# A change to a kernel

A Trainium2 kernel in raw Bass. Each change is traced through the code before it is run; then its result is given, and at the end why.

## The inputs

From the reference program:

~~~python
D_MODEL = 1024
BATCH = 1
SEQ = 256
DEPTH = 1
SSD_HEADS = 16
SSD_HEAD_DIM = 64
SSD_INNER = SSD_HEADS * SSD_HEAD_DIM
SSD_GROUPS = 2
SSD_STATE = 128
SSD_CONV = 4
SSD_CHUNK = 128
CONV_CH = SSD_INNER + 2 * SSD_GROUPS * SSD_STATE
SB_HEADS = 8
SB_HEAD_DIM = 64
SB_INNER = SB_HEADS * SB_HEAD_DIM
SB_BLOCK = 128
N_BRANCH = 2
MEM_LEN = 256
XA_HEADS = 4
XA_HEAD_DIM = 128
XA_INNER = XA_HEADS * XA_HEAD_DIM
N_EXPERTS = 32
TOP_K = 4
D_FF = D_MODEL
SWIGLU_LIMIT = 7.0
SWIGLU_ALPHA = 1.702
MOE_BLOCK = 256
EPS = 1e-6
SPLIT_Z = SSD_INNER
SPLIT_XBC = SPLIT_Z + CONV_CH
SPLIT_DT = SPLIT_XBC + SSD_HEADS
SPLIT_Q = SPLIT_DT + SB_INNER
SPLIT_K = SPLIT_Q + SB_INNER
SPLIT_V = SPLIT_K + SB_INNER
N_IN = SPLIT_V + N_BRANCH * D_MODEL
kernel_name = "hybrid_ssd_stickbreak_moe_block"
~~~

The reference program's inputs, by name, type and shape:

~~~text
x: float32 [1, 256, 1024]
mem: float32 [1, 256, 1024]
g_mix: float32 [1, 1024]
w_in: float32 [1, 1024, 6160]
conv_w: float32 [1, 4, 1536]
conv_b: float32 [1, 1536]
dt_bias: float32 [1, 16]
a_log: float32 [1, 16]
d_skip: float32 [1, 16]
g_ssd: float32 [1, 1024]
w_ssd_out: float32 [1, 1024, 1024]
w_sb_out: float32 [1, 512, 1024]
w_out: float32 [1, 1024, 1024]
g_xattn: float32 [1, 1024]
g_mem: float32 [1, 1024]
w_xq: float32 [1, 1024, 512]
w_xkv: float32 [1, 1024, 1024]
w_xo: float32 [1, 512, 1024]
g_moe: float32 [1, 1024]
w_router: float32 [1, 1024, 32]
b_router: float32 [1, 32]
w_gu: float32 [1, 32, 1024, 2048]
b_gu: float32 [1, 32, 2048]
w_down: float32 [1, 32, 1024, 1024]
b_down: float32 [1, 32, 1024]
g_final: float32 [1024]
~~~

## The kernel

This version passes the check below. Parts that the changes do not touch are left out, as marked.

~~~python
from contextlib import ExitStack
import numpy as np
import concourse.bass as bass
from concourse import mybir
F32 = mybir.dt.float32
F32R = mybir.dt.float32r
BF16 = mybir.dt.bfloat16
U32 = mybir.dt.uint32
I32 = mybir.dt.int32
ALU = mybir.AluOpType
ACT = mybir.ActivationFunctionType
AX = mybir.AxisListType
P = 128
D = 1024
T = 256
TB = T // P
KD = D // P
# ... lines 18 to 20 left out
NCB = (D + 2 * GRP * NST) // P
# ... lines 22 to 26 left out
COL_Z, COL_XBC = 0, D
# ... lines 28 to 34 left out
SW = 512
# ... lines 36 to 46 left out
def stripes():
    s = [("xbc", "w_in", COL_XBC + SW * i, KD, "channel", "act") for i in range(3)]
    s += [("q", "w_in", COL_Q, KD, "channel", "act"), ("k", "w_in", COL_K, KD, "channel", "act"),
          ("v", "w_in", COL_V, KD, "token", "act")]
    s += [("z", "w_in", COL_Z + SW * i, KD, "token", "act") for i in range(2)]
    s += [("gate", "w_in", COL_G + SW * i, KD, "token", "act") for i in range(4)]
    for i in range(2):
        s += [("ssd_out", "w_ssd_out", SW * i, KD, "token", "dve"),
              ("sb_out", "w_sb_out", SW * i, SB_IN // P, "token", "dve")]
    s += [("xk", "w_xkv", 0, KD, "channel", "act")]
    s += [("out", "w_out", SW * i, KD, "token", "dve") for i in range(2)]
    s += [("xv", "w_xkv", H_XA * DX, KD, "token", "act")]
    s += [("xq", "w_xq", 0, KD, "channel", "act")]
    s += [("xo", "w_xo", SW * i, H_XA * DX // P, "token", "dve") for i in range(2)]
    return s
STRIPES = stripes()
FIRST = {}
for _n, _s in enumerate(STRIPES):
    FIRST.setdefault(_s[0], _n)
CHUNKS = [(n, c) for n, st in enumerate(STRIPES) for c in range(st[3] // 4)]
CHUNKS.remove((FIRST["xv"], 1))
CHUNKS.insert(CHUNKS.index((FIRST["xq"], 1)) + 1, (FIRST["xv"], 1))
CHUNK_AT = {c: i for i, c in enumerate(CHUNKS)}
FRONT_CH = len(CHUNKS)
EMPTIED = sorted(range(len(STRIPES)), key=lambda n: CHUNK_AT[(n, STRIPES[n][3] // 4 - 1)])
def emptied(n):
    if STRIPES[n][0] == "xbc":
        return "conv", 4 * (n + 1)
    before = EMPTIED[:EMPTIED.index(n) + 1]
    return STRIPES[n][5], sum(STRIPES[i][5] == STRIPES[n][5] and STRIPES[i][0] != "xbc" for i in before)
def products_done(n):
    return CHUNK_AT[(n, STRIPES[n][3] // 4 - 1)] + 1
SPLIT = 3
KT = 4
RING_SPLIT = RING - 2 * SPLIT - 1
LO_DVE = 2
LAST_RAW = FRONT_CH - RING_SPLIT
X_SLOT, HALF_SLOT = RING_SPLIT, RING_SPLIT + 1
def slot(m):
    return m % RING_SPLIT
def filled(m):
    return 16 * sum(slot(i) == slot(m) for i in range(m + 1))
LO_HALF = KT // 2
def lo_tile(m, k):
    if m == 0:
        return ("dve", k + 1) if k < LO_HALF else ("pool", k - LO_HALF + 1)
    if m < LO_DVE:
        return "dve", KT * m - LO_HALF + k + 1
    return "pool", LO_HALF + KT * (m - LO_DVE) + k + 1
def lo_counts(m):
    return dict(lo_tile(m, k) for k in range(KT))
def lo_count(m):
    return lo_tile(m, KT - 1)
def hi_count(m, k):
    return k + 1 if m == 0 else KT + m
def halves_pair(m):
    return (HALF_SLOT + 2 * (m % SPLIT)) // 2
QUADS = 5
RING_QUADS = RING // 4
KV_QUAD, SPARE_QUAD = RING_QUADS, RING_QUADS + 1
QUAD_ORDER = [KV_QUAD, 0, 1, 2, SPARE_QUAD]
STEP_PR = BODY * EXP_PR
assert (LAST_RAW % RING_SPLIT, RING_SPLIT, X_SLOT) == (2, 5, 5)
assert STEP_PR % OLD_PAIRS == 0
assert PAIRS == 2 * QUADS and halves_pair(FRONT_CH - 3) == 3 and halves_pair(FRONT_CH - 1) == 5
DN_PR = EXP_PR - GU_PR
MAIN_PR = NE * EXP_PR
def gu_at(n, c):
    return c if n == 0 else n * EXP_PR - DN_PR + c
def dn_at(n, c):
    return (n + 1) * EXP_PR - DN_PR + GU_PR + c if n < NE - 1 else MAIN_PR - DN_PR + c
ONCE = PAIRS
GATHERED_IN = {3: (0, 2, 4, 6), **{n: (2 * (n % GE),) for n in range(GE, NE - GE)}}
GATHERS_BY = {n: GE + sum(len(GATHERED_IN.get(i, ())) for i in range(n + 1)) for n in range(NE)}
TURNED_IN = 6
BIASED_IN = (29, 30)
FIN_IN = (28, 29)
EARLY = [(0, 3), (1, 0), (1, 1), (0, 2), (0, 0), (1, 2), (1, 3)]
HALVED = 5 * QUADS
SHIFTED = 2 * HALVED
LAST_WHOLE = MAIN_PR // 2 - 11
def home(m):
    return (m - (ONCE < m < SHIFTED)) % PAIRS
def whole(quad):
    return HALVED <= quad <= LAST_WHOLE
def pair_sem(m):
    return home(m) - home(m) % 2 if whole(m // 2) else home(m)
def pair_filled(m):
    if m == ONCE:
        return 16
    return 16 * sum(i != ONCE and pair_sem(i) == pair_sem(m) and not (whole(i // 2) and i % 2)
                    for i in range(m + 1 if not whole(m // 2) else m - m % 2 + 1))
def last_user(m):
# ... lines 140 to 147 stand in the diff
SQUARED = {"x": 1, "y": 5, "mem": 7, "h1": 8, "h2a": 9, "h2b": 10, "final0": 11, "final1": 12}
ROW_MIX, ROW_XATTN, ROW_MEM, ROW_SSD = 0, KD, 2 * KD, 3 * KD
ROW_CW = 4 * KD
ROW_CB = ROW_CW + CONV * NCB
ROW_FIN = ROW_CB + NCB
ROWS = ROW_FIN + KD
def build(nc, x, mem, g_mix, w_in, conv_w, conv_b, dt_bias, a_log, d_skip, g_ssd, w_ssd_out,
          w_sb_out, w_out, g_xattn, g_mem, w_xq, w_xkv, w_xo, g_moe, w_router, b_router,
          w_gu, b_gu, w_down, b_down, g_final, out):
    mats = {"w_in": w_in[0], "w_xkv": w_xkv[0], "w_ssd_out": w_ssd_out[0], "w_sb_out": w_sb_out[0],
            "w_out": w_out[0], "w_xq": w_xq[0], "w_xo": w_xo[0]}
    ctx = ExitStack()
    with ctx:
        def sb(name, shape, dt=F32):
            return ctx.enter_context(nc.sbuf_tensor(name, shape, dt))
        def sem(name):
            return ctx.enter_context(nc.semaphore(name))
        def aligned():
            return -(-nc.sbuf_base // 32) * 32
        aligned_of = {}
        ring_at = aligned()
        ring = sb("ring", [P, RING, CH])
        h_at = aligned()
        h = sb("h", [P, TB, D])
        nT_at = aligned()
        nT = sb("nT", [P, KD, T])
        once = nc.alloc_sbuf_tensor_at("once", [P, 2, CH], F32, offset=h_at)
        xT_hi = nc.alloc_sbuf_tensor_at("xT_hi", [P, KD, T], F32R, offset=ring_at + RING_SPLIT * CH * 4)
        xT_lo = nc.alloc_sbuf_tensor_at("xT_lo", [P, KD, T], F32R, offset=nT_at)
        w_parts = nc.alloc_sbuf_tensor_at("w_parts", [P, SPLIT, 2, CH], F32R, offset=ring_at + HALF_SLOT * CH * 4)
        w_hi, w_lo = w_parts[:, :, 0, :], w_parts[:, :, 1, :]
        xbuf = sb("xbuf", [P, 3072])
        spare_at = aligned()
        spare = sb("spare", [P, 2, CH])
        xcT_at = aligned()
        xcT = sb("xcT", [P, NCB, T])
        aligned_of["qT"] = aligned()
        qT = sb("qT", [P, H_SB // 2, T])
        spare_quad = nc.alloc_sbuf_tensor_at("spare_quad", [P, 4, CH], F32, offset=spare_at)
        aligned_of["xs"] = aligned()
        xs = sb("xs", [P, TB, D])
        kv_at = aligned()
        kv = sb("kv", [P, CH])
        small = sb("small", [P, CH])
        gates_at = aligned()
        gates = sb("gates", [P, TB, 2 * D])
        xn_at = aligned()
        xn = sb("xn", [P, TB, D])
        kv_quad = nc.alloc_sbuf_tensor_at("kv_quad", [P, 4, CH], F32, offset=kv_at)
        aligned_of["scr"] = aligned()
        scr = sb("scr", [P, 4, 512])
        aligned_of["junk"] = aligned()
        junk_t = sb("junk", [P, 2 * TB * TABW])
        pcol = sb("pcol", [P, ROWS])
        ident = sb("ident", [P, P])
        ones = sb("ones", [P, P])
        u_strict = sb("u_strict", [P, P])
        front_tri = sb("front_tri", [P, 4, P])
        nones, u_incl, l_strict, nl_incl = (front_tri[:, i, :] for i in range(4))
        identx = sb("identx", [P, TABW])
        iota_s = sb("iota_s", [P, SLOTS])
        iota_e = sb("iota_e", [P, NE])
        wr = sb("wr", [P, KD, NE])
        gmoe = sb("gmoe", [P, KD])
        head_rows = sb("head_rows", [P, 3, H_SSD])
        brt = sb("brt", [P, NE])
        ss = sb("ss", [P, 16])
        mhalf = sb("mhalf", [P, 4])
        lg = sb("lg", [P, TB, NE])
        top8 = sb("top8", [P, TB, 8])
        idx8 = sb("idx8", [P, TB, 8], U32)
        idxf = sb("idxf", [P, TB, TOPK])
        g4 = sb("g4", [P, TB, TOPK])
        rsm = sb("rsm", [P, 8])
        xas = sb("xas", [P, 3, 2 * H_XA])
        mask = sb("mask", [P, TB, NE], BF16)
        ones_b = sb("ones_b", [P, P], BF16)
        strict_b = sb("strict_b", [P, P], BF16)
        gate_d = sb("gate_d", [P, TB, NE])
        gateT = sb("gateT", [2 * NE, TB, P])
# ... lines 228 to 240 left out
        kT = kv[:, 0:D].rearrange("p (c t) -> p c t", t=T)
        v = kv[:, D:].rearrange("p (b d) -> p b d", b=TB)
        scr2 = small[:, 0:1024].rearrange("p (a b) -> p a b", a=2)
# ... lines 244 to 248 left out
        z = xbuf[:, 0:TB * D].rearrange("p (b d) -> p b d", b=TB)
        xw = xbuf[:, TB * D:TB * D + D]
        merged = z
# ... lines 252 to 259 left out
        gfac = scr2
# ... lines 261 to 266 left out
        prob = xbuf[:, 0:TB * D].rearrange("p (u m) -> p u m", m=T)
# ... lines 268 to 271 left out
        hn_hi = nc.alloc_sbuf_tensor_at("hn_hi", [P, TB, D], F32R, offset=h_at)
        hn_lo = nc.alloc_sbuf_tensor_at("hn_lo", [P, TB, D], F32R, offset=xn_at)
        bdn = xs[:, 0, 0:SW]
# ... lines 275 to 311 left out
        ps = ctx.enter_context(nc.psum_tensor("ps", [P, 8, 512], F32))
# ... lines 313 to 324 left out
        normed, normed_act, sq_dve = sem("normed"), sem("normed_act"), sem("sq_dve")
# ... lines 326 to 331 left out
        stripe_out = {"act": sem("stripe_out_act"), "dve": sem("stripe_out_dve"), "conv": conv_done}
# ... lines 333 to 343 left out
        sb_lg, sb_log, sb_sp, sb_acc, sb_min, sb_w, sb_wm, sb_o, sb_out = map(
            sem, ("sb_lg", "sb_log", "sb_sp", "sb_acc", "sb_min", "sb_w", "sb_wm", "sb_o", "sb_out"))
# ... lines 346 to 365 left out
        def low_part(eng, ops, name, m, tiles=range(KT)):
            eng.wait_ge(slot_full[slot(m)], filled(m))
            for k in tiles:
                eng.wait_ge(hi_ready, hi_count(m, k))
                c = slice(k * SW, (k + 1) * SW)
# ... lines 371 to 376 left out
        def _(sp_):
# ... lines 378 to 396 left out
            def first_free(q):
# ... lines 398 to 409 left out
                elif r == KV_QUAD:
                    sp_.wait_ge(stripe_out["dve"], emptied(FIRST["sb_out"] + 2)[1])
# ... lines 412 to 421 left out
            for m, (n, c) in enumerate(CHUNKS):
# ... lines 423 to 426 left out
                src = mats[mat][c * 4 * P:(c + 1) * 4 * P, col:col + SW]
# ... lines 428 to 446 left out
                if m == CHUNK_AT[(FIRST["xk"], 1)]:
                    sp_.wait_ge(sb_o, 4)
                    for i in range(4):
                        sp_.dma_start(bgu[quadrant(i), :], b_gu[0, :, i * SW:(i + 1) * SW]).then_inc(moe_in, 16)
                if m == CHUNK_AT[(FIRST["xv"], 0)]:
                    sp_.wait_ge(chunk_used, products_done(FIRST["sb_out"] + 2))
# ... lines 453 to 469 left out
            for n in range(2, NE + 1):
# ... lines 471 to 479 left out
                if n == NE - 3:
                    sp_.wait_ge(chunk_used, FRONT_CH + gu_at(NE - GE - 1, GU_PR))
                    for half in range(2):
                        sp_.dma_start(bdn[quadrant(half), :], b_down[0, :, half * SW:(half + 1) * SW]
# ... lines 484 to 514 left out
        def _(pool):
            def root(name, c0, cols, width, dve_sums=0):
# ... lines 517 to 520 left out
                nc.gpsimd.tensor_scalar(s, s, 1.0 / width, EPS, ALU.mult, ALU.add).then_inc(mean_sq, 1)
# ... lines 522 to 540 left out
            root("x", 0, 2, D, 1)
# ... lines 542 to 545 left out
            nc.gpsimd.tensor_tensor(wr[:], wr[:], gmoe[:].unsqueeze(2).broadcast_to([P, KD, NE]),
                                    ALU.mult).then_inc(wr_ready, 1)
# ... lines 548 to 561 left out
            root("y", 4, 4, D // GRP)
            low_part(pool, nc.gpsimd, "pool", 23)
            root("mem", 2, 2, D)
            for m in range(24, 38):
                low_part(pool, nc.gpsimd, "pool", m)
            root("h1", 8, 2, D, 2)
            for m in range(38, FRONT_CH):
                low_part(pool, nc.gpsimd, "pool", m)
            root("h2a", 10, 1, D)
            root("h2b", 11, 1, D)
            pool.wait_ge(hn_hi_ready, 1)
            nc.gpsimd.tensor_tensor(hn_lo[:], hn2[:], hn_hi[:], ALU.subtract).then_inc(hn_lo_ready, 1)
            root("final0", 12, 1, D)
            root("final1", 13, 1, D)
        N_CONST = 5 + 4 + 2 + 4 * 2
        @block.tensor
        def _(pe):
            mm = nc.tensor.matmul
            xT, memT2, sbT2, oT2 = (xT_hi, xT_lo), (mem_hi, mem_lo), (sb_hi, sb_lo), (o_hi, o_lo)
            def stripe(n, src, parts=(0, 1), tr=None, tiles=None, blocks=range(TB)):
                _, _, _, kt, layout, _ = STRIPES[n]
                b0 = 2 * (n % 2)
                if n >= 2 and parts[0] == 0 and blocks[0] == 0:
                    eng, count = emptied(n - 2)
                    pe.wait_ge(stripe_out[eng], count)
# ... lines 587 to 595 left out
            def low_tile(m, k):
                eng, count = lo_tile(m, k)
                pe.wait_ge(lo_ready[eng], count)
            def pairs(m, src):
                hi, lo = (w[:, m % SPLIT, :].rearrange("p (k n) -> p k n", k=4) for w in (w_hi, w_lo))
                return [(hi, src[0]), (lo, src[0]), (hi, src[1])]
            def channel_products(n, src, c, b0, tiles):
                passes = pairs(CHUNK_AT[(n, c)], src)
                if n == 0:
                    first_products(c, b0, passes)
                    return
                for cb in range(4):
                    if n == FIRST["xq"] and c == 1 and cb == 2:
                        i.then_inc(xq_half, 1)
                    for k in range(4):
                        if cb == 0:
                            if tiles is not None:
                                pe.wait_ge(tiles, 4 * c + k + 1)
                            low_tile(CHUNK_AT[(n, c)], k)
                        for q, (w, a) in enumerate(passes):
                            i = mm(ps[:, b0 + cb // 2, (cb % 2) * T:(cb % 2 + 1) * T],
                                   w[:, k, cb * P:(cb + 1) * P], a[:, 4 * c + k, :],
                                   start=(c == 0 and k == 0 and q == 0 and cb % 2 == 0),
                                   stop=(c == 1 and k == 3 and q == len(passes) - 1), skip_group_check=True)
                i.then_inc(chunk_used, 1)
            def first_products(c, b0, passes):
                m = CHUNK_AT[(0, c)]
                for q in (0, 2, 1):
                    w, a = passes[q]
                    for k in range(4):
                        t = 4 * c + k
                        if q == 0:
                            pe.wait_ge(hi_ready, hi_count(m, k))
                            pe.wait_ge(x_hi_dve if t < 2 else x_hi, t + 1 if t < 2 else t - 1)
                        elif q == 2:
                            pe.wait_ge(x_lo, t + 1)
                        else:
                            low_tile(m, k)
                        for cb in range(4):
                            i = mm(ps[:, b0 + cb // 2, (cb % 2) * T:(cb % 2 + 1) * T],
                                   w[:, k, cb * P:(cb + 1) * P], a[:, t, :],
                                   start=(t == 0 and q == 0 and cb % 2 == 0), stop=(t == KD - 1 and q == 1),
                                   skip_group_check=True)
                i.then_inc(chunk_used, 1)
            def head_products(n, b, passes):
                for q, (w, a) in enumerate(passes):
                    if b == 0 and q == 2:
                        pe.wait_ge(xa_olo, 2)
                    for k in range(4):
                        if b == 0 and q == 0:
                            pe.wait_ge(xa_oout, k // 2 + 1)
                        if b == 0 and q == 1:
                            low_tile(CHUNK_AT[(n, 0)], k)
                        elif b == 0 and q == 0:
                            pe.wait_ge(hi_ready, hi_count(CHUNK_AT[(n, 0)], k))
                        i = mm(ps[:, 2 * (n % 2) + b, :], a[:, k, b * P:(b + 1) * P], w[:, k, :],
                               start=(k == 0 and q == 0), stop=(k == 3 and q == 2))
                return i
            def token_products(n, src, c, b0, tiles, blocks=range(TB), middle=None):
                passes = pairs(CHUNK_AT[(n, c)], src)
                for b in blocks:
                    if n == FIRST["xo"]:
                        i = head_products(n, b, passes)
                        continue
                    for k in range(4):
                        if middle is not None and k == 3:
                            middle()
                        if b == 0:
                            if tiles is not None:
                                pe.wait_ge(tiles, 4 * c + k + 1)
                            low_tile(CHUNK_AT[(n, c)], k)
                        for q, (w, a) in enumerate(passes):
                            i = mm(ps[:, b0 + b, :], a[:, 4 * c + k, b * P:(b + 1) * P], w[:, k, :],
                                   start=(c == 0 and k == 0 and q == 0),
                                   stop=(4 * c + k == STRIPES[n][3] - 1 and q == len(passes) - 1))
                if b == TB - 1:
                    i.then_inc(chunk_used, 1)
                elif n == FIRST["xo"] + 1:
                    i.then_inc(xo_half, 1)
            def transposes(n, src):
# ... lines 676 to 682 stand in the diff
                        i.then_inc(tr_done, 1)
            def pair_transposes(src, quarters):
                for j in quarters:
                    for k in (2 * j, 2 * j + 1):
                        for b in range(TB):
                            i = nc.tensor.transpose(ps[:, K_BANK[j], k % 2 * T + b * P:k % 2 * T + (b + 1) * P],
                                                    src[:, b, k * P:(k + 1) * P], ident[:])
                    i.then_inc(tr_done, 1)
            def ones_products(times, bank=2):
                for _ in range(times):
                    mm(ps[:, bank, 0:P], ones[:], ones[:], start=True, stop=True)
            pe.wait_ge(consts, 2)
            ones_products(WARM[0])
            pe.wait_ge(prm_in, 16 * 7)
            pe.wait_ge(consts, 5)
            nc.tensor.transpose(ps[:, 3, 0:ROWS], prow, ident[0:ROWS, 0:ROWS]).then_inc(pt_done, 1)
            ones_products(WARM[1])
            pe.wait_ge(normed_act, 1)
            pe.wait_ge(normed, NORMED[TR_X])
            pair_transposes(xn, (0, 1, 2, 3))
            for n in range(3):
                stripe(n, xT, tiles=x_lo if n == 0 else None)
            pe.wait_ge(consts, 9)
            pe.wait_ge(dt_hi, 1)
            pe.wait_ge(dt_lo, 1)
            for k in range(KD):
                for q, (w, a) in enumerate(((w_dt_hi, xT_hi), (w_dt_lo, xT_hi), (w_dt_hi, xT_lo))):
                    i = mm(ps[0:H_SSD, 4, 0:T], w[:, k, :], a[:, k, :], start=(k == 0 and q == 0),
                           stop=(k == KD - 1 and q == 2))
            i.then_inc(dt_chan, 1)
            stripe(FIRST["q"], xT, parts=(0,))
            pe.wait_ge(dt_taken, 1)
            for b in range(TB):
                i = nc.tensor.transpose(ps[:, 4, b * H_SSD:(b + 1) * H_SSD], dtT[:, b * P:(b + 1) * P],
                                        ident[0:H_SSD, 0:H_SSD])
            i.then_inc(dt_proj, 1)
            stripe(FIRST["q"], xT, parts=(1,))
            stripe(FIRST["k"], xT)
            pe.wait_ge(da_ready, 1)
            da = dt4[:, 5, :, :].rearrange("p b h -> p (b h)")
            mm(ps[:, 4, 32:64], u_incl, da, start=True, stop=True)
            mm(ps[:, 4, 64:96], l_strict, da, start=True, stop=True).then_inc(cs_done, 1)
            pe.wait_ge(silu_done, 3)
            for b in range(TB):
                for g in range(GRP):
                    i = mm(ps[:, 5, (b * GRP + g) * P:(b * GRP + g + 1) * P], xcT[:, 8 + g, b * P:(b + 1) * P],
                           xcT[:, 10 + g, b * P:(b + 1) * P], start=True, stop=True)
            i.then_inc(cb_done, 1)
            def xs_transposes(half):
                if half:
                    pe.wait_ge(xs_out, 2)
                for b in range(TB):
                    for k in range(4):
                        i = nc.tensor.transpose(ps[:, 6 + b, k * P:(k + 1) * P],
                                                xcT[:, 4 * half + k, b * P:(b + 1) * P], ident[:])
                i.then_inc(xs_tr, 1)
            xs_transposes(0)
            stripe(FIRST["v"], xT, parts=(0,))
            xs_transposes(1)
            pe.wait_ge(cs_exp, 1)
            for g in range(GRP):
                i = nc.tensor.transpose(ps[:, 4, g * P:(g + 1) * P], xcT[:, 8 + g, 0:P], ident[:])
            i.then_inc(xs_tr, 1)
            stripe(FIRST["v"], xT, parts=(1,))
            def seg(j):
                pe.wait_ge(d_ready, j + 1)
                if j >= 2:
                    pe.wait_ge(e_ready, j - 1)
                else:
                    pe.wait_ge(xs_out, 4)
                mm(ps[:, 6 + j % 2, :], l_strict, dfac[:, j % 2, :], start=True, stop=True).then_inc(seg_done, 1)
            def y_diag(j):
                pe.wait_ge(g_ready, j + 1)
                b, q = j // 4, j % 4
                if j == 0:
                    pe.wait_ge(xdt_ready, 1)
                    pe.wait_ge(xs_out, 5)
                if b == 1 and q % 2 == 0:
                    pe.wait_ge(y_taken, q // 2 + 1)
                for i4 in range(4):
# ... lines 763 to 791 left out
            def sb_logits(i):
# ... lines 793 to 797 left out
                else:
                    pe.wait_ge(sb_out, i - 1)
# ... lines 800 to 850 left out
            pe.wait_ge(normed, NORMED[TR_Y])
# ... lines 852 to 854 left out
            pe.wait_ge(sb_out, 4)
# ... lines 856 to 858 left out
            pe.wait_ge(normed, NORMED[TR_MEM])
            pair_transposes(memx, (0, 1, 2, 3))
            stripe(FIRST["sb_out"], sbT2)
            stripe(FIRST["ssd_out"] + 2, xT)
            stripe(FIRST["sb_out"] + 2, sbT2)
            stripe(FIRST["xk"], memT2, parts=(0,), tiles=m_lo)
            pe.wait_ge(m_lo, KD)
            transposes(TR_MERGED, merged)
# ... lines 867 to 869 left out
            pe.wait_ge(stripe_out["dve"], emptied(FIRST["out"])[1])
# ... lines 871 to 873 left out
            pe.wait_ge(stripe_out["dve"], emptied(FIRST["out"] + 1)[1])
            pair_transposes(h, (2, 3))
            stripe(FIRST["xq"], xT, tiles=h_lo)
            for hd in range(H_XA):
                if hd == 0:
                    pe.wait_ge(xq_out, 1)
                elif hd == 2:
                    pe.wait_ge(stripe_out["act"], emptied(FIRST["xq"])[1])
# ... lines 882 to 893 left out
            for hd in range(H_XA):
                if hd == 0:
                    pe.wait_ge(stripe_out["act"], emptied(FIRST["xv"])[1])
# ... lines 897 to 904 left out
            pe.wait_ge(stripe_out[emptied(n - 1)[0]], emptied(n - 1)[1])
# ... lines 906 to 915 left out
            pe.wait_ge(stripe_out["dve"], emptied(n)[1])
# ... lines 917 to 939 left out
            ones_products(WARM[2], 4)
# ... lines 941 to 1165 left out
        def _(act):
            af = nc.scalar.activation
            count = [0]
            def step(ins):
                count[0] += 1
                ins.then_inc(act_step, 1)
                act.wait_ge(act_step, count[0])
# ... lines 1173 to 1189 left out
            def empty(n, func=ACT.Copy, scale=1.0, ahead=True):
# ... lines 1191 to 1200 left out
                else:
                    dst = {"v": lambda: v[:, :, :], "xv": lambda: xv,
                           "z": lambda: z[:, :, i * SW:(i + 1) * SW],
                           "gate": lambda: gates[:, :, i * SW:(i + 1) * SW]}[name]()
                return af(dst, src, func, scale=scale).then_inc(stripe_out["act"], 1)
# ... lines 1206 to 1211 left out
            def first_high(tiles):
                act.wait_ge(slot_full[slot(0)], filled(0))
                for k in tiles:
                    c = slice(k * SW, (k + 1) * SW)
# ... lines 1216 to 1309 left out
            act.wait_ge(stripe_out["act"], emptied(FIRST["z"] + 1)[1])
# ... lines 1311 to 1330 left out
            act.wait_ge(stripe_out["act"], emptied(FIRST["gate"] + 3)[1])
            for half in range(2):
                af(gates[:, half, :], gates[:, half, :], ACT.Sigmoid).then_inc(gate_sig, 1)
            splits_to(28)
            high_tiles(TR_MEM, mem_hi, pcol[:, ROW_MEM:ROW_MEM + KD], (0, 1, 2, 3), m_hi)
# ... lines 1336 to 1347 left out
            act.wait_ge(stripe_out["dve"], emptied(FIRST["out"] + 1)[1])
# ... lines 1349 to 1357 left out
            af(xqT[:, 2:4, :], ps[:, 2 * (n % 2) + 1, :].rearrange("p (c t) -> p c t", t=T), ACT.Copy,
               scale=DX ** -0.5).then_inc(stripe_out["act"], 1)
# ... lines 1360 to 1381 left out
            act.wait_ge(stripe_out["dve"], emptied(FIRST["xo"])[1])
# ... lines 1383 to 1404 left out
            def take_gain(i):
                act.wait_ge(fin_done, i + 1)
                half = slice(i % 2 * SW, (i % 2 + 1) * SW)
# ... lines 1408 to 1445 left out
        def _(dve):
            V = nc.vector
            count = [0]
            def step(ins):
                count[0] += 1
                ins.then_inc(dve_step, 1)
                dve.wait_ge(dve_step, count[0])
            def squares(dst, src, c0):
                V.tensor_tensor_reduce(out=dst[:, 1, :], in0=src[:, 1, :], in1=src[:, 1, :], scale=1.0, scalar=0.0,
                                       op0=ALU.mult, op1=ALU.add,
                                       accum_out=ss[:, c0 + 1:c0 + 2]).then_inc(sq_dve, 1)
            def normalise(dst, src, c0, blocks=(1,)):
                for b in blocks:
                    V.tensor_scalar(dst[:, b], src[:, b], ss[:, c0 + b:c0 + b + 1], None,
                                    ALU.mult).then_inc(normed, 1)
# ... lines 1461 to 1468 left out
            def low_tiles(lo, hi, gain, quarters, high, ready, first=0):
                for j in quarters:
                    dve.wait_ge(high, 2 * (j - first) + 2)
                    for k in (2 * j, 2 * j + 1):
                        V.scalar_tensor_tensor(out=lo[:, k, :], in0=ps[:, K_BANK[j], k % 2 * T:(k % 2 + 1) * T],
                                               scalar=gain[:, k:k + 1], in1=hi[:, k, :], op0=ALU.mult,
                                               op1=ALU.subtract).then_inc(ready, 1)
            dve.wait_ge(tr_done, 1)
            for k in range(2):
                V.tensor_scalar(xT_hi[:, k, :], ps[:, K_BANK[0], k * T:(k + 1) * T], g_mix_k[:, k:k + 1], None,
                                ALU.mult).then_inc(x_hi_dve, 1)
# ... lines 1480 to 1485 left out
            def convolve(c):
                n, cb = c // 4, c % 4
                raw = ps[:, 2 * (n % 2) + cb // 2, (cb % 2) * T:(cb % 2 + 1) * T]
                for tap in range(3):
# ... lines 1490 to 1492 left out
                    i = V.scalar_tensor_tensor(out=xcT[:, c, back:], in0=raw[:, 0:T - back],
                                               scalar=pcol[:, ROW_CW + tap * NCB + c:ROW_CW + tap * NCB + c + 1],
                                               in1=xcT[:, c, back:], op0=ALU.mult, op1=ALU.add)
                    if tap < 2:
                        step(i)
# ... lines 1498 to 1507 left out
            V.tensor_tensor(dt4[:, 0], ps[:, 4, 0:32].rearrange("p (b h) -> p b h", b=TB), per_head(0),
                            ALU.add).then_inc(dt_raw, 1)
            dve.wait_ge(dt_raw, 1)
            V.scalar_tensor_tensor(out=dt4[:, 1], in0=dt4[:, 0], scalar=-1.0, in1=dt4[:, 0],
                                   op0=ALU.mult, op1=ALU.max).then_inc(dt_raw, 1)
            dve.wait_ge(dt_log, 1)
            step(V.scalar_tensor_tensor(out=dt4[:, 4], in0=dt4[:, 0], scalar=0.0, in1=dt4[:, 3],
                                        op0=ALU.max, op1=ALU.add))
            dve.wait_ge(a_ready, 1)
            V.scalar_tensor_tensor(out=dt4[:, 5], in0=dt4[:, 4], scalar=-1.0, in1=per_head(1),
                                   op0=ALU.mult, op1=ALU.mult).then_inc(da_ready, 1)
            dve.wait_ge(da_ready, 1)
            def d_factor(j):
# ... lines 1521 to 1523 left out
                V.tensor_tensor(dfac[:, j % 2, :].rearrange("p (h l) -> p h l", h=4),
                                u_incl.unsqueeze(1).broadcast_to([P, 4, P]),
                                dt4[:, 5, b, 4 * q:4 * q + 4].unsqueeze(2).broadcast_to([P, 4, P]),
                                ALU.mult).then_inc(d_ready, 1)
            def g_factor(j):
# ... lines 1529 to 1532 left out
                V.tensor_tensor(gfac[:, j % 2, :].rearrange("p (h l) -> p h l", h=4),
                                efac[:, j % 2, :].rearrange("p (h l) -> p h l", h=4),
                                cbm[:, b * GRP + q // 2, :].unsqueeze(1).broadcast_to([P, 4, P]),
                                ALU.mult).then_inc(g_ready, 1)
# ... lines 1537 to 1540 left out
            V.tensor_tensor(cbm[:], ps[:, 5, :].rearrange("p (c l) -> p c l", c=4),
                            u_incl.unsqueeze(1).broadcast_to([P, 4, P]), ALU.mult).then_inc(cbm_ready, 1)
# ... lines 1543 to 1546 left out
            for b in range(TB):
                i = V.tensor_tensor(xdt[:, b, :].rearrange("p (h d) -> p h d", d=PD),
                                    xs[:, b, :].rearrange("p (h d) -> p h d", d=PD), heads(dt4[:, 4, b, :]), ALU.mult)
                if b == 0:
                    step(i)
                else:
                    i.then_inc(xdt_ready, 1)
            for b in range(TB):
                xb = xs[:, b, :].rearrange("p (h d) -> p h d", d=PD)
                step(V.tensor_tensor(xb, xb, heads(head_rows[:, 2, :]), ALU.mult))
            def take_y(b, half):
                dve.wait_ge(ydiag, 4 * b + 2 * half + 2)
                yy = xs[:, b, half * 512:(half + 1) * 512]
                V.tensor_tensor(yy, ps[:, 4 + half, :], yy, ALU.add).then_inc(y_taken, 1)
# ... lines 1561 to 1565 left out
            V.tensor_tensor(xw.rearrange("p (h d) -> p h d", d=PD), xdt[:, 0, :].rearrange("p (h d) -> p h d", d=PD),
                            heads(dt4[:, 7, 0, :]), ALU.mult).then_inc(xw_ready, 1)
# ... lines 1568 to 1570 left out
            d_factor(4)
            d_factor(5)
            take_y(0, 1)
            g_factor(4)
            g_factor(5)
            d_factor(6)
            d_factor(7)
            take_y(1, 0)
            g_factor(6)
            g_factor(7)
            take_y(1, 1)
            dve.wait_ge(yoff_done, 1)
            dve.wait_ge(ydiag, 8)
            yo = gfac[:].rearrange("p a b -> p (a b)").rearrange("p (h d) -> p h d", d=PD)
            V.tensor_tensor(yo, ps[:, 6:8, :].rearrange("p a (h d) -> p (a h) d", d=PD), heads(dt4[:, 6, 1, :]),
                            ALU.mult).then_inc(yoff_taken, 1)
            dve.wait_ge(yoff_taken, 1)
            dve.wait_ge(y_taken, 4)
            step(V.tensor_tensor(xs[:, 1, :], xs[:, 1, :], gfac[:].rearrange("p a b -> p (a b)"), ALU.add))
            def diag(t):
                return [t[:, e, :].rearrange("p (c t) -> p c t", t=P)[:, 0:3:2, :] for e in range(2)]
            keep = u_strict[:].unsqueeze(1).broadcast_to([P, 2, P])
            def sb_softplus(i):
                dve.wait_ge(sb_log, i + 1)
                step(V.scalar_tensor_tensor(out=sp[i % 2], in0=ps[:, 4 + 2 * (i % 2):6 + 2 * (i % 2), 0:SBC],
                                            scalar=0.0, in1=sp[i % 2], op0=ALU.max, op1=ALU.add))
                a, b = diag(sp[i % 2])
                step(V.tensor_tensor(a, a, keep, ALU.mult))
                V.tensor_tensor(b, b, keep, ALU.mult).then_inc(sb_sp, 1)
            def sb_clip(i):
                dve.wait_ge(sb_acc, i + 1)
                if i >= 2:
                    dve.wait_ge(sb_o, i - 1)
                V.tensor_scalar(wsb[i % 2], ps[:, 4 + 2 * (i % 2):6 + 2 * (i % 2), 0:SBC], 0.0, None,
                                ALU.min).then_inc(sb_min, 1)
            def sb_mask(i):
                dve.wait_ge(sb_w, i + 1)
                a, b = diag(wsb[i % 2])
                step(V.tensor_tensor(a, a, keep, ALU.mult))
                V.tensor_tensor(b, b, keep, ALU.mult).then_inc(sb_wm, 1)
            def sb_take(i):
                dve.wait_ge(sb_o, i + 1)
                step(V.tensor_copy(sb_hi[:, i, :], ps[:, 4 + 2 * (i % 2), 0:T]))
                V.tensor_tensor(sb_lo[:, i, :], ps[:, 4 + 2 * (i % 2), 0:T], sb_hi[:, i, :],
                                ALU.subtract).then_inc(sb_out, 1)
            dve.wait_ge(cb_done, 1)
            dve.wait_ge(yoff_done, 1)
            sb_softplus(0)
            sb_softplus(1)
            dve.wait_ge(silu_z, 1)
            V.tensor_tensor(xs[:], xs[:], z, ALU.mult).then_inc(y_full, 1)
            sb_clip(0)
            sb_clip(1)
            sb_mask(0)
            sb_mask(1)
            sb_take(0)
            sb_take(1)
            dve.wait_ge(rstd, 2)
            for b in range(TB):
                step(V.tensor_scalar(xs[:, b, 0:512], xs[:, b, 0:512], ss[:, 4 + 2 * b:5 + 2 * b], None, ALU.mult))
                V.tensor_scalar(xs[:, b, 512:], xs[:, b, 512:], ss[:, 5 + 2 * b:6 + 2 * b], None,
                                ALU.mult).then_inc(normed, 1)
            sb_softplus(2)
            sb_softplus(3)
            sb_clip(2)
            sb_clip(3)
            sb_mask(2)
            sb_mask(3)
            sb_take(2)
            sb_take(3)
            g_ssd_k = pcol[:, ROW_SSD:ROW_SSD + KD]
            low_tiles(xT_lo, xT_hi, g_ssd_k, (0, 1), y_hi, y_lo)
            dve.wait_ge(rstd, 3)
            normalise(memx, memx, 2, blocks=(0, 1))
            low_tiles(xT_lo, xT_hi, g_ssd_k, (2, 3), y_hi, y_lo)
            dve.wait_ge(gate_sig, 2)
            for n in range(2):
                c = slice(n * SW, (n + 1) * SW)
                s = FIRST["ssd_out"] + 2 * n
                dve.wait_ge(chunk_used, products_done(s))
# ... lines 1651 to 1663 stand in the diff
                for b in range(TB):
                    dve.wait_ge(xhi_ready, 2 * half + b + 1)
                    k, t = slice(4 * half, 4 * half + 4), slice(b * P, (b + 1) * P)
                    V.tensor_tensor(xT_lo[:, k, t], ps[:, 4 + 2 * b + half, :].rearrange("p (k t) -> p k t", k=4),
                                    xT_hi[:, k, t], ALU.subtract).then_inc(xlo_ready, 1)
            def add_stripe(name, n):
                s = FIRST[name] + n
                hc = h[:, :, n * SW:(n + 1) * SW]
                dve.wait_ge(chunk_used, products_done(s))
                V.tensor_tensor(hc, ps[:, 2 * (s % 2):2 * (s % 2) + 2, :], hc,
                                ALU.add).then_inc(stripe_out["dve"], 1)
            g_xattn_k = pcol[:, ROW_XATTN:ROW_XATTN + KD]
            add_stripe("out", 0)
            low_tiles(xT_lo, xT_hi, g_xattn_k, (0, 1), h_hi, h_lo)
            add_stripe("out", 1)
            dve.wait_ge(stripe_out["dve"], emptied(FIRST["out"] + 1)[1])
            squares(z, h, 8)
            low_tiles(xT_lo, xT_hi, g_xattn_k, (2, 3), h_hi, h_lo)
            dve.wait_ge(rstd, 4)
            for hd in range(H_XA):
                dve.wait_ge(xa_lg, hd + 1)
                u = slice(2 * hd, 2 * hd + 2)
                step(V.tensor_reduce(xas[:, 0, u], ps[:, 4 + hd, :].rearrange("p (b m) -> p b m", b=TB),
                                     AX.X, ALU.max, negate=True))
                V.tensor_tensor(xas[:, 0, u], xas[:, 0, u], ss[:, 8:8 + TB], ALU.mult).then_inc(xa_max, 1)
            for hd in range(H_XA):
                dve.wait_ge(xa_exp, 2 * hd + 2)
                u = slice(2 * hd, 2 * hd + 2)
                step(V.reciprocal(xas[:, 2, u], xas[:, 1, u]))
                V.tensor_tensor(prob[:, u, :], prob[:, u, :], xas[:, 2, u].unsqueeze(2).broadcast_to([P, TB, T]),
                                ALU.mult).then_inc(xa_prob, 1)
            for hd in range(2):
                dve.wait_ge(xa_tr, hd + 1)
                V.tensor_copy(probT[:, hd].rearrange("p m t -> p (m t)"), ps[:, 4 + hd, :]).then_inc(xa_trout_dve, 1)
            for i in range(2):
                dve.wait_ge(xa_oout, i + 1)
                V.tensor_tensor(o_lo[:, 2 * i:2 * i + 2, :].rearrange("p h t -> p (h t)"), ps[:, 4 + i, :],
                                o_hi[:, 2 * i:2 * i + 2, :].rearrange("p h t -> p (h t)"),
                                ALU.subtract).then_inc(xa_olo, 1)
            add_stripe("xo", 0)
            n = FIRST["xo"] + 1
            def add_block(b):
                hc = h[:, b, SW:2 * SW]
                V.tensor_tensor(hc, ps[:, 2 * (n % 2) + b, :], hc, ALU.add).then_inc(h2_added, 1)
            def h2_copy(half, b, bank, nth):
                dve.wait_ge(tr_done, 4 * TR_H2 + nth)
                V.tensor_copy(nT[:, 4 * half:4 * half + 4, b * P:(b + 1) * P],
                              ps[:, bank, :].rearrange("p (k t) -> p k t", k=4)).then_inc(h2_dve, 1)
            def next_sel(col):
                V.tensor_copy(sel, identx[:, bass.ds(col, GE)].unsqueeze(2)
                              .broadcast_to([P, GE, SLOTS])).then_inc(sel_ready, 1)
            dve.wait_ge(xo_half, 1)
            add_block(0)
            h2_copy(0, 1, 5, 2)
            h2_copy(1, 0, H2_BANKS[0], 3)
            dve.wait_ge(chunk_used, products_done(n))
            add_block(1)
            dve.wait_ge(consts, N_CONST)
            next_sel(0)
            dve.wait_ge(late_in, 48)
            for b in range(TB):
                dve.wait_ge(rstd, 5 + b)
                dve.wait_ge(rt_done, b + 1)
                step(V.scalar_tensor_tensor(out=lg[:, b, :], in0=ps[:, 6 + b, 0:NE],
                                            scalar=ss[:, 10 + b:11 + b], in1=brt[:], op0=ALU.mult, op1=ALU.add))
                step(V.max(out=top8[:, b, :], in_=lg[:, b, :]))
                step(V.max_index(out=idx8[:, b, :], in_max=top8[:, b, :], in_values=lg[:, b, :]))
                step(V.tensor_copy(idxf[:, b], idx8[:, b, 0:TOPK]))
                step(V.tensor_tensor(oh4[:, b], iota_e[:].unsqueeze(1).broadcast_to([P, TOPK, NE]),
                                     idxf[:, b].unsqueeze(2).broadcast_to([P, TOPK, NE]), ALU.is_equal))
                with nc.allow_low_precision(reason="sums of zeros and ones"):
                    V.tensor_reduce(mask[:, b], oh4[:, b].rearrange("p j e -> p e j"), AX.X,
                                    ALU.add).then_inc(rt_mask, 1)
            V.tensor_scalar(rsm[:, 0:TB], top8[:, :, 0], -1.0, None, ALU.mult).then_inc(rt_max, 1)
            dve.wait_ge(rt_mask, 2)
            dve.wait_ge(rk_done, 1)
            r0 = rankx[:, :, 0:NE]
            step(V.scalar_tensor_tensor(out=r0, in0=ps[:, 7, 0:TB * NE].rearrange("p (b e) -> p b e", b=TB),
                                        scalar=1.0, in1=mask[:], op0=ALU.add, op1=ALU.mult))
            iota_b = iota_s[:].unsqueeze(1).broadcast_to([P, GE, SLOTS])
# ... lines 1744 to 1750 left out
            def take_gathered(buf, k0, bank=7):
                g = gmoe[:, k0:k0 + 2].unsqueeze(2).broadcast_to([P, 2, T])
                V.tensor_tensor(buf[:, k0:k0 + 2, :], ps[:, bank, :].rearrange("p (k s) -> p k s", k=2), g,
                                ALU.mult).then_inc(gather_out, 1)
# ... lines 1755 to 1761 left out
            step(V.reciprocal(rsm[:, 4:4 + TB], rsm[:, 2:2 + TB]))
            step(V.tensor_tensor(g4[:], g4[:], rsm[:, 4:4 + TB].unsqueeze(2).broadcast_to([P, TB, TOPK]), ALU.mult))
            step(V.tensor_tensor(ohg, oh4, g4[:].unsqueeze(3).broadcast_to([P, TB, TOPK, NE]), ALU.mult))
            V.tensor_reduce(gate_d[:], ohg.rearrange("p b j e -> p b e j"), AX.X, ALU.add).then_inc(rt_mask, 1)
            dve.wait_ge(rt_mask, 3)
            step(V.memset(rankx[:, :, NPASS * NE:], -1.0))
            step(V.memset(gatex[:, :, NPASS * NE:], 0.0))
            for p_ in range(NPASS):
                c = slice(p_ * NE, (p_ + 1) * NE)
                if p_:
                    step(V.tensor_scalar(rankx[:, :, c], r0, -float(SLOTS * p_), None, ALU.add))
                step(V.tensor_copy(gatex[:, :, c], gate_d[:]))
# ... lines 1774 to 1776 left out
            def selections(gr, n, hot=onehot_r):
                dve.wait_ge(hot_ready, gr + 1)
                for b in range(TB):
                    i = V.tensor_tensor(gatehot[:, b],
                                        hot[:, b].unsqueeze(2).broadcast_to([P, GE, 2, SLOTS]),
                                        gatex[:, b, bass.ds(gr * GE, GE)].unsqueeze(2).unsqueeze(2)
                                        .broadcast_to([P, GE, 2, SLOTS]), ALU.mult)
# ... lines 1784 to 1787 left out
            def activations(n, used):
# ... lines 1789 to 1793 left out
                V.scalar_tensor_tensor(out=ul, in0=ul, scalar=1.0, in1=gl, op0=ALU.add,
                                       op1=ALU.mult).then_inc(up_ready, 1)
                dve.wait_ge(up_ready, n + 1)
                dve.wait_ge(sg_ready, n + 1)
                V.tensor_tensor(actv.rearrange("s (k q) -> s k q", k=8), ul.rearrange("s (q k) -> s k q", k=8),
                                sg.rearrange("s (q k) -> s k q", k=8), ALU.mult).then_inc(act_ready, 1)
# ... lines 1800 to 1851 left out
            for b in range(TB):
                dve.wait_ge(rstd, 7 + b)
                V.scalar_tensor_tensor(out=xn[:, b, :], in0=whole[b], scalar=ss[:, 12 + b:13 + b], in1=gfin,
                                       op0=ALU.mult, op1=ALU.mult).then_inc(out_ready, 1)
# ... lines 1856 to 1858 left out
def kernel(**inputs):
# ... lines 1860 to 1867 left out
    args.append(nc.dram_tensor("out_h", (1, T, D), F32, kind="ExternalOutput").ap())
# ... lines 1869 to 1871 left out
~~~

## The check

Each version is built for the chip and then run in the instruction-level simulator with its race detector on. The run must end, and the outputs must be finite and agree with the reference within bounds. A version can fail by a data race, a semaphore race, a deadlock, NaN or inf, wrong values, a read of memory that it has not written, or a refusal by the build. The simulator fills memory that was never written with NaN and refuses most reads of bytes that still belong to an earlier tile.

## Change 1, to the kernel above

~~~diff
--- before.py
+++ after.py
@@ -140,8 +140,8 @@
     return max(i for i in range(m - m % 2 if whole(m // 2) else m)
                if i != ONCE and (home(i) == home(m) or whole(m // 2) and home(i) // 2 == home(m) // 2))
 TR_X, TR_Y, TR_MEM, TR_MERGED, TR_H1, TR_H2 = range(6)
-NORMED = [1, 3, 5, 7]
-WARM = (18, 8, 10)
+NORMED = [1, 3, 5]
+WARM = (18, 8, 4)
 XLO = {TR_MERGED: (2, 4)}
 K_BANK = (5, 7, 4, 6)
 H2_BANKS = (4, 5)
@@ -676,7 +676,7 @@
                 for half in range(2):
                     for b in range(TB):
                         if half == 0:
-                            pe.wait_ge(normed, NORMED[n])
+                            pe.wait_ge(stripe_out["dve"], emptied(FIRST["sb_out"] + 2)[1])
                         for k in range(4):
                             i = nc.tensor.transpose(ps[:, 4 + 2 * b + half, k * P:(k + 1) * P],
                                                     src[:, b, (4 * half + k) * P:(4 * half + k + 1) * P], ident[:])
@@ -1651,13 +1651,11 @@
                 V.tensor_tensor(merged[:, :, c], ps[:, 2 * (s % 2):2 * (s % 2) + 2, :], gates[:, :, c],
                                 ALU.mult).then_inc(stripe_out["dve"], 1)
                 s += 1
+                stick = ps[:, 2 * (s % 2):2 * (s % 2) + 2, :]
                 dve.wait_ge(chunk_used, products_done(s))
-                V.tensor_tensor(scr2[:], ps[:, 2 * (s % 2):2 * (s % 2) + 2, :],
-                                gates[:, :, D + n * SW:D + (n + 1) * SW], ALU.mult).then_inc(stripe_out["dve"], 1)
-                dve.wait_ge(stripe_out["dve"], 2 * n + 2)
-                i = V.tensor_tensor(merged[:, :, c], merged[:, :, c], scr2[:], ALU.add)
-                i.then_inc(normed, 1)
-                dve.wait_ge(normed, NORMED[TR_MEM] + n + 1)
+                step(V.tensor_tensor(stick, stick, gates[:, :, D + n * SW:D + (n + 1) * SW], ALU.mult))
+                dve.wait_ge(stripe_out["dve"], 2 * n + 1)
+                V.tensor_tensor(merged[:, :, c], stick, merged[:, :, c], ALU.add).then_inc(stripe_out["dve"], 1)
                 if n == 0:
                     low_tiles(mem_lo, mem_hi, pcol[:, ROW_MEM:ROW_MEM + KD], (0, 1, 2, 3), m_hi, m_lo)
             for half in range(2):
~~~

### Trace

1. The hunks in order.
   - Constants: `NORMED` goes from `[1, 3, 5, 7]` to `[1, 3, 5]`, and the last entry of `WARM` from 10 to 4.
   - `transposes`, TensorE: the wait on `normed` becomes a wait on `stripe_out["dve"]` at `emptied(FIRST["sb_out"] + 2)[1]`.
   - The merge loop, VectorE: the second product is written in place to PSUM (`stick`) instead of to `scr2`. The sum reads `stick` and `merged` and increments `stripe_out["dve"]`. The product goes through `step` (`dve_step`). The increment of `normed` and the wait on it are gone.

2. `NORMED`. The printed uses are `NORMED[TR_X]`, `NORMED[TR_Y]` and `NORMED[TR_MEM]`, indices 0, 1 and 2, so a list of three suffices. Index 3 was used through `NORMED[n]` in `transposes(TR_MERGED, merged)`, and that line is replaced. The old `NORMED[TR_MEM] + n + 1` in the merge loop is removed too.
   Are the earlier values of `normed` disturbed? The increments for x, y (one per block, two) and mem (`blocks=(0, 1)`, two) give 1, 3, 5, and all precede the removed increments in the VectorE stream. Nothing printed waits for 6 or 7 any longer. Hidden lines cannot be examined for a bare number.

3. `WARM[2]`. `ones_products(WARM[2], 4)` runs four products of `ones` into bank 4 instead of ten, each with `start=True, stop=True`. They increment nothing, so no count changes. Does any order rest on their duration? No printed wait refers to them, and a shorter run only brings later TensorE work forward, which still stands behind its own waits. Closed.

4. Stripe numbers. xbc 0-2, q 3, k 4, v 5, z 6-7, gate 8-11, then ssd_out 12, sb_out 13, ssd_out 14, sb_out 15, xk 16, out 17-18, xv 19, xq 20, xo 21-22. `FIRST["sb_out"] + 2` is 15. The stripes of engine "dve" in emptying order begin 12, 13, 14, 15, so `emptied(15)` is `("dve", 4)`, and 17 gives 5.

5. Increments of `stripe_out["dve"]`. New code, n=0: the first product on stripe 12 gives 1, the sum gives 2. n=1: the product on stripe 14 gives 3, the sum gives 4. There are still two per trip, so `add_stripe("out", 0)` still gives 5 and all later thresholds hold. The wait `2 * n + 1` is 1 at n=0 and 3 at n=1, each the number of increments issued before it. No later increment can stand in for an earlier one, because the VectorE queue stops at this wait. Closed.

6. Does the sum read a finished product? `step(V.tensor_tensor(stick, stick, gates...))` increments `dve_step` and VectorE waits on the new count, since the Trainium skill's VectorE page says the drain alone does not make a same-engine read-after-write safe. The other input, `merged[:, :, c]`, is the output of the first product, which incremented to 1 or 3, and the wait covers it. `count[0]` in `step` is counted at build time, so two extra calls shift only later values, consistently. Closed.

7. Legality of the in-place PSUM product. `ps` is F32, so the write is 4-byte as the PSUM page requires. The inputs are `stick` (PSUM) and `gates` (SBUF), then `stick` and `merged` (SBUF): one PSUM tensor input each, within that page's limit. Output and input name the same elements at the same step, so no shifted overlap arises, and the page on VectorE gives PSUM operands no two-port mode. The shapes are [P, 2, 512] for `stick`, `gates[:, :, D + n*SW:...]` and `merged[:, :, c]`, all equal. All start at partition 0, so the quadrant hang does not apply.

8. Banks. For s=13, `2 * (13 % 2)` is 2, so banks 2-3; s=15 also uses banks 2-3; s=12 and 14 use banks 0-1. Can TensorE write banks 2-3 while VectorE holds `stick`? Stripe 15 begins behind `emptied(13)`, count 2, which the sum of n=0 now provides, after its last access to `stick`. Stripe 17 (out, banks 2-3) has `emptied(15)`, count 4, the sum of n=1. If count 2 still came from the product, stripe 15 could overwrite `stick` under the sum; moving the increment closes this. Before VectorE touches `stick` it waits for `chunk_used` at `products_done(s)`, so stripe 13 or 15 has finished. Stripe 14 meanwhile writes banks 0-1 behind count 1, after the first product read them.
   The next matmul into banks 2-3 starts with `start=(c == 0 and k == 0 and q == 0)`, which overwrites; values left by VectorE do not enter the sum.

9. The transposes. Both passes of b at half 0 wait for 4. Reaching 4 takes all four increments, including both sums, so every column of `merged` is final. Previously 7 on `normed` meant the same two sums. The function is used by `transposes(TR_MERGED, merged)`; another call with n=4 or 5 would have indexed beyond the old list of four, and calls with 0 to 2 appear as `pair_transposes` instead. The remaining lines of the function keep their old form.

10. Deadlock. TensorE order is sb_out 13, ssd_out 14, sb_out 15, xk 16 `parts=(0,)`, `wait_ge(m_lo, KD)`, transposes. VectorE n=0 needs the products of 12 and 13. The sum then gives 2 and releases 15. `low_tiles(mem_lo...)` needs `m_hi` from ScalarE, which reads the mem transposes issued before stripe 13. n=1 needs 14 and 15, both already released by 1 and 2. Stripe 16 needs count 3, from the first product of n=1, which needs only 14. No cycle: VectorE needs nothing from stripe 16 before giving 4.

11. The removed wait after the sum. Formerly VectorE waited for the sum before `low_tiles` at n=0. Now `low_tiles` may overlap the sum's tail. It writes `mem_lo` and reads banks 5, 7, 4, 6 and `mem_hi`; the sum reads `stick` in banks 2-3 and reads and writes `merged`. `merged` has to survive until the transposes, after `m_lo` is complete, so `mem_lo` cannot share its bytes without destroying the result in the passing version. At n=1 the next product writes the other 512 columns. After n=1 the `xT_lo` writes stand behind `xhi_ready`, which follows the transposes.

12. Memory freed by count 4. `kv_quad` is 4 x 2048 floats, covering `kv` (2048), `small` (2048) and `gates` (4096). SP waits for 4 in the `KV_QUAD` branch. That count now comes after the last read of `gates`: the product of n=1 was awaited by `step` before the sum issued. `scr2` in `small` is no longer touched here at all. The count arrives later than before, and nothing it needs depends on this fill (step 10), as far as the printed lines show.

13. Weighing. The arithmetic is the same in fp32. The riskiest new access is the in-place product and sum in banks 2-3 against stripe 15 or 17 on TensorE; it is closed by `.then_inc(stripe_out["dve"], 1)` on the sum together with `pe.wait_ge(stripe_out[eng], count)`. What remains is a hidden use of `normed` or the old timing. The forecast is a pass.

Verdict before the run: it passes the check (chance of passing: 90 in 100).

### Result

The version passed the check.

## Why change 1 passed

A near version deadlocked:

~~~text
DeadlockException: Deadlock detected!
simulate(): machine quiescent with 57 timeline(s) still parked — deadlock:
  core 0 I-1219: parked on SemWait { wait: SyncWait { sync_type: semaphore, id: 136, ant_name: Some("hi_ready"), wait_mode: sem_ge_imm, wait_value: Some(37), wait_reg: None }, receive_overhead_ns: 35 }
  core 0 I-171: parked on SemWait { wait: SyncWait { sync_type: semaphore, id: 140, ant_name: Some("lo_ready_pool"), wait_mode: sem_ge_imm, wait_value: Some(130), wait_reg: None }, receive_overhead_ns: 0 }
[cut]
~~~

From that version to this one:

~~~diff
--- before.py
+++ after.py
@@ -677,5 +677,5 @@
                     for b in range(TB):
                         if half == 0:
-                            pe.wait_ge(stripe_out["dve"], emptied(FIRST["out"] - 1)[1])
+                            pe.wait_ge(stripe_out["dve"], emptied(FIRST["sb_out"] + 2)[1])
                         for k in range(4):
                             i = nc.tensor.transpose(ps[:, 4 + 2 * b + half, k * P:(k + 1) * P],
~~~

The easiest place to break is the replaced wait in `transposes`. It names the semaphore `stripe_out["dve"]` by hand and takes only the count from `emptied(...)[1]`, so the stripe passed in must itself be emptied by "dve".

`FIRST["sb_out"] + 2` is stripe 15, and `emptied` gives ("dve", 4). The merge loop raises the semaphore twice per trip. The fourth increment sits on the last sum, so all of `merged` is final when TensorE passes.

The near version used `FIRST["out"] - 1`, stripe 16, which is xk, an "act" stripe. Its count is 10: q, k, v, two z, four gate and xk. Only eight stripes are marked "dve" (two each of ssd_out, sb_out, out, xo), so the wait for 10 can never be met and TensorE stops.

The printed parks fit work queued around that stop. `hi_ready` 37 is `KT + m` and `lo_ready_pool` 130 is `2 + 4 * (m - 2) + 4`, both with m = 33, the second chunk of stripe 17 (out). The TensorE park itself is not among the uncut lines, so its place there is likely, but the differing line fixes the cause.

In PSUM, stripes 15 and 17 wait for counts 2 and 4, now given by the sums that last read `stick`. The deciding rule, that a threshold must be reachable on the semaphore waited on, comes from the code.

On a chip. No chip run of this version is shown, and a pass in the simulator leaves that open.

The trace in hindsight. The forecast was right. Step 4 decided it with `("dve", 4)`, and steps 5, 9 and 10 carried it: two increments per trip, four before the transposes, no cycle. Step 8 closed the bank reuse. Step 2 left open a bare-number use of `normed` in omitted lines, and step 12 rested on the printed part of the SP stream; step 11 took the source of `xhi_ready` from omitted lines. The result settles these doubts for the simulator. Step 4 wrote down the engine with the count, but the trace never noted that the new line discards that engine, which is how the near version's act stripe went unnoticed.

To carry over. When a wait names its semaphore by hand but takes the count from a helper that returns an engine and a count, check that the helper's engine is that semaphore's, and that the count does not exceed its total increments.
